# A change to a kernel

A Trainium2 kernel in raw Bass. Each change is traced through the code before it is run; then its result is given, and at the end why.

## The inputs

From the reference program:

~~~python
D_MODEL = 1024
BATCH = 1
SEQ = 512
DEPTH = 1
N_META = 16
BLOCK = 128
META_PAD = BLOCK - N_META
HEAD_DIM = 64
SB_HEADS = (D_MODEL // 2) // HEAD_DIM
RWKV_HEADS = (D_MODEL // 2) // HEAD_DIM
SB_WIDTH = SB_HEADS * HEAD_DIM
RWKV_WIDTH = RWKV_HEADS * HEAD_DIM
MIX_WIDTH = SB_WIDTH + RWKV_WIDTH
D_FF = 2816
W_LORA = 32
A_LORA = 32
G_LORA = 96
N_RWKV_COLS = 3 * RWKV_WIDTH + W_LORA + A_LORA + G_LORA
IN_COLS = 3 * SB_WIDTH + N_RWKV_COLS
RMS_EPS = 1e-6
LNX_EPS = 64e-5
GRID_W = 64
A_HEADS = 4
B_HEADS = 8
NA_ROWS_MAX = 8
NA_COLS = 16
C_HEADS = 8
C_KV_HEADS = 2
WINDOW = 128
T5_BUCKETS = 32
T5_MAX_DIST = 128
N_BRANCH = 3
BRANCH_W = 512
A_COLS = 3 * A_HEADS * 2 * HEAD_DIM
B_COLS = 3 * B_HEADS * HEAD_DIM
C_COLS = (C_HEADS + 2 * C_KV_HEADS) * HEAD_DIM
IN_COLS_2 = A_COLS + B_COLS + C_COLS
EPS = 1e-6
NEG = -1e30
_drawn_inputs = setup_inputs
def setup_inputs(seed=0):
    out = dict(first_inputs(seed))
    for name, value in second_inputs(seed + 1).items():
        if name != "x":
            out[name + "_2"] = value
    return out
def setup_inputs(seed=0):
    import zlib
    import numpy as np
    out = dict(_drawn_inputs(seed))
    spreads = {}
    factors = {'ffn1_norm': 4.651,
     'mix_norm': 2.909,
     'rwkv_w_up': 3.522,
     'rwkv_k_k': 20.167,
     'rwkv_k_a': 2.77,
     'rwkv_lnx_w': 21.291,
     'rwkv_lnx_b': 21.362,
     'ffn2_norm': 6.824,
     'lambda_q2_2': 4.614,
     'lambda_k2_2': 175.288,
     'subln_gain_2': 2.885,
     'sink_logits_2': 66.333,
     'norm_ffn2_2': 3.049}
    for name, (base, spread) in spreads.items():
        noise = np.random.default_rng([zlib.crc32(name.encode()), seed]).standard_normal(out[name].shape)
        drawn = base * np.exp(spread * noise) if base else spread * noise
        out[name] = __import__('jax').numpy.asarray(drawn.astype(out[name].dtype))
    for name, factor in factors.items():
        out[name] = (out[name] * factor).astype(out[name].dtype)
    return out
~~~

## The kernel

This version passes the check below. Parts that the changes do not touch are left out, as marked.

~~~python
import math
from contextlib import ExitStack
import numpy as np
# ... lines 4 to 9 stand in the diff
D = 1024
DT = D // 128
NM, SEQ = 16, 512
L = NM + SEQ
HALF = L // 2
DFF = 2816
FT = DFF // 128
HD = 64
# ... lines 18 to 20 left out
NH = 8
CH = 64
# ... lines 23 to 28 stand in the diff
def _vec_columns():
    at = 0
    for name, n in [("ffn1_norm", 8), ("mix_norm", 8), ("ffn2_norm", 8), ("final_norm", 8),
# ... lines 32 to 38 left out
NVEC = _vec_columns()
# ... lines 40 to 45 left out
C_COLMASK = C_RESET + L
NCONST = C_COLMASK + SEQ
# ... lines 48 to 84 left out
class Counter:
    def __init__(self, sem):
        self.sem, self.value = sem, 0
    def add(self, n):
        self.value += n
        return (self, self.value)
class Queue:
    def __init__(self, sem):
        self.counter, self.steps = Counter(sem), []
    def do(self, issue, *after):
        mark = self.counter.add(1)
        self.steps.append((after, issue, mark[0].sem, 1))
        return mark
    def dma(self, counter, issue, *after):
        mark = counter.add(16)
        self.steps.append((after, issue, counter.sem, 16))
        return mark
    def wait(self, *after):
        self.steps.append((after, None, None, 0))
    def last(self):
        return (self.counter, self.counter.value)
    def emit(self, eng):
        seen = {}
        for after, issue, sem, n in self.steps:
            for mark in after:
                if mark is None or mark[1] == 0:
                    continue
                counter, value = mark
                if seen.get(id(counter), 0) < value:
                    eng.wait_ge(counter.sem, value)
# ... lines 115 to 193 stand in the diff
            block.sync(lambda eng: sync.emit(eng))
            block.gpsimd(lambda eng: pool.emit(eng))
# ... lines 196 to 198 left out
        def pcols(pair, R, lo=0, hi=128):
            return PS[lo:hi, 2 * pair:2 * pair + 2, 0:HALF] if R is FULL else PS[lo:hi, 2 * pair, 0:SEQ]
        def tcols(t, R):
            return t.rearrange("p (a b) -> p a b", a=2) if R is FULL else t[:, NM:L]
        def spans(pair, R, lo=0, hi=128):
            if R is FULL:
# ... lines 205 to 227 stand in the diff
        loaded = sync.dma(s_load, lambda e: e.dma_start(X[:, :, NM:L], dram["x_real"]))
        for q in compute:
# ... lines 230 to 297 stand in the diff
                    dst[0:n, i, :], PS[0:n, bank, 0:cols], ACT.Copy), mark)
# ... lines 299 to 331 stand in the diff
                ACT.Copy), done, *rfree)
            pairs.give(pair, copied)
            t, tfree = tmp_ring.take()
# ... lines 335 to 337 left out
            mixed = dve.do(lambda e: e.scalar_tensor_tensor(
                out=dst, in0=TMP[0:rows, t, :], scalar=mu, in1=RAW[0:rows, r, 1:L + 1],
                op0=ALU.mult, op1=ALU.add), diff)
            raw_ring.give(r, mixed)
# ... lines 342 to 360 stand in the diff
        sp_free, at_free = [], []
        def stick_breaking(h, sp_free, at_free):
            lo = HD * (h % 2)
# ... lines 364 to 439 left out
        for h in range(NH):
            sp_free, at_free = stick_breaking(h, sp_free, at_free)
# ... lines 442 to 462 stand in the diff
            lora = pool.dma(s_lora, lambda e, q=q, name=name, r0=r0, r1=r1: e.dma_start(
                LORA[r0:r1, q, :], dram[name]), pe.last(), act.last(), dve.last(), pool.last())
        pairs = Ring(4)
# ... lines 466 to 472 left out
            def issue(e):
                for a in range(2):
                    last = e.matmul(PS[:, 2 * pair + a, 0:HALF], lhs, rhs[:, a * HALF:(a + 1) * HALF],
                                    start=True, stop=True)
                return last
            return pair, pe.do(issue, *after, *free)
        done_tile = None
        for c in range(4):
            cols = slice(128 * c, 128 * c + 128)
            pair, u = wide(LORA[0:32, 0, cols], WA[0:32, :], lora, tanh)
            sig = act.do(lambda e, c=c, pair=pair: e.activation(
# ... lines 484 to 521 left out
            done_tile = dve.do(lambda e, c=c: e.tensor_tensor(Rr[:, c, :], Rr[:, c, :], DEC[:, c, :],
                                                              ALU.mult))
        RHO, CHI = Rr, Kk
# ... lines 525 to 544 stand in the diff
        dve.do(lambda e: e.memset(ST[:, 0, :], 0.0))
        pairs = Ring(3)
        singles = Ring(2)
        blocks = [(a, n, [(o, min(CH, n - o)) for o in range(0, n, CH)]) for a, n in TOK]
        state = 0
# ... lines 550 to 556 stand in the diff
                        zeroed, *block_end)
            def scores(left, w, *after):
                pair, free = pairs.take()
# ... lines 560 to 566 left out
            def masked(dst, pair, mask, done):
                m = dve.do(lambda e: e.tensor_tensor(
                    dst[0:n, :, 0:n], ps_wide(pair, n),
                    cst(mask, n, n).unsqueeze(1).broadcast_to([n, 8, n]), ALU.mult), done, *block_end)
                pairs.give(pair, m)
# ... lines 572 to 578 stand in the diff
                cst("rw_first_u", n, n).unsqueeze(1).broadcast_to([n, 8, n]), ALU.mult), nt)
            eye = cst("ident", n, n).unsqueeze(1).broadcast_to([n, 8, n])
            ti = dve.do(lambda e: e.tensor_tensor(TI[0:n, :, 0:n], TI[0:n, :, 0:n], eye, ALU.add), ti)
# ... lines 582 to 591 left out
                def issue(e, src=src, pair=pair):
                    for p in range(4):
                        last = e.transpose(PS[0:n, 2 * pair, 128 * p:128 * p + 128], src[:, p, tok],
                                           cst("ident"))
                    return last
# ... lines 597 to 602 left out
            def issue(e, pair=pair):
                for h in range(NH):
                    last = e.matmul(PS[0:n, 2 * pair, h * HD:(h + 1) * HD], XT[0:n, h, 0:n],
                                    VT[0:n, h * HD:(h + 1) * HD], start=True, stop=True)
                return last
# ... lines 608 to 611 left out
            for b in [x for x in LEVELS if x < n]:
# ... lines 613 to 618 left out
                    def issue(e):
                        for h in range(NH):
                            last = e.matmul(PS[0:n, 2 * pair + h // 4, 128 * (h % 4):128 * (h % 4) + n],
                                            lhs[0:n, h, 0:n], rhs[0:n, h, 0:n], start=True, stop=True)
                        return last
# ... lines 624 to 630 left out
                ti = dve.do(lambda e, pt=pt: e.tensor_tensor(TI[0:n, :, 0:n], TI[0:n, :, 0:n],
# ... lines 632 to 645 left out
                def issue(e, bank=bank, rows=rows, S0=S0, t0=t0, C=C):
                    for p in range(4):
                        last = e.matmul(PS[rows, 6 + bank, 128 * p:128 * p + 128], KAPPA[:, p, t0:t0 + C],
                                        S0[:, 128 * p:128 * p + 128], start=True, stop=True)
                    return last
# ... lines 651 to 655 left out
                def issue(e, bank=bank, rows=rows):
                    for h in range(NH):
                        last = e.matmul(PS[rows, 6 + bank, h * HD:(h + 1) * HD], UI[rows, h, rows],
                                        RS[rows, h * HD:(h + 1) * HD], start=True, stop=True)
                    return last
# ... lines 661 to 698 left out
        for a, n, chunks in blocks:
            state, block_end = rwkv_block(a, n, chunks, state, block_end)
# ... lines 701 to 710 stand in the diff
            pair, s1 = wide(cst("pair_ones"), yt)
            mean = act.do(lambda e, i=i, pair=pair: e.activation(v2(MEAN[:, i, :]), two(pair), ACT.Copy,
                                                                 scale=1.0 / HD), s1, *free)
# ... lines 714 to 724 left out
            t2 = dve.do(lambda e, i=i, c=c: e.scalar_tensor_tensor(
                out=CEN[:, i, :], in0=CEN[:, i, :], scalar=vec("lnx_b", c), in1=BONUS[:, c, :],
                op0=ALU.add, op1=ALU.add), t1)
            pair, gate = wide(LORA[0:96, 2, 128 * c:128 * c + 128], XG[0:96, :], g_in, lora)
            fin = dve.do(lambda e, i=i, yt=yt, pair=pair: e.tensor_tensor(
# ... lines 730 to 765 stand in the diff
        small = pool.dma(s_small, lambda e: e.dma_start(WIN[0:12, :], dram["window_mask"]))
        pair, free = pairs.take()
        pair2, free2 = pairs.take()
        def issue(e, banks=(2 * pair, 2 * pair + 1, 2 * pair2)):
            for i, b in enumerate(banks):
                w = min(512, NREL - 512 * i)
                last = e.matmul(PS[0:12, b, 0:w], TAB[0:32, :], HOT[0:32, 512 * i:512 * i + w],
                                start=True, stop=True)
            return last
        done = pe.do(issue, small, *free, *free2)
        for i, b in enumerate((2 * pair, 2 * pair + 1, 2 * pair2)):
            w = min(512, NREL - 512 * i)
            rows = dve.do(lambda e, i=i, b=b, w=w: e.tensor_copy(
                ROWS[0:12, 0, 512 * i:512 * i + w], PS[0:12, b, 0:w]), done)
        pairs.give(pair, rows)
        pairs.give(pair2, rows)
# ... lines 782 to 796 stand in the diff
        pair, free = pairs.take()
        done = pe.do(lambda e, pair=pair: e.matmul(PS[:, 2 * pair, 0:2], cst("ones", 64), SM[0:64, 0:2],
                                                   start=True, stop=True), l1, l2, *free)
        lam_e = act.do(lambda e, pair=pair: e.activation(SM[:, 2:4], PS[:, 2 * pair, 0:2], ACT.Exp), done)
        pairs.give(pair, lam_e)
        lam = dve.do(lambda e: e.scalar_tensor_tensor(out=SM[:, 4:5], in0=SM[:, 3:4], scalar=-lam_init,
# ... lines 803 to 818 stand in the diff
        wide_ring = Ring(3)
        out_ring = Ring(2)
        p_ring, pt_ring, st_ring = Ring(NP), Ring(2), Ring(4)
        hank_ring, bias_ring = Ring(1), Ring(2)
        def probabilities(q_ap, segments, bias_of, bias_ready, sink=None):
            total = sum(k.shape[1] for k in segments)
# ... lines 825 to 828 left out
            def issue(e):
                at = 0
# ... lines 831 to 859 left out
            def issue(e):
                last = e.transpose(PS[0:NM, 2 * pair + 1, 0:128], P[:, pi, 0:NM], cst("ident"))
                for i in range(n - 1):
                    last = e.transpose(PS[:, 2 * pair, 128 * i:128 * i + 128],
                                       P[:, pi, NM + 128 * i:NM + 128 * i + 128], cst("ident"))
                return last
# ... lines 866 to 886 left out
        s_hank = Counter(sem("s_hank"))
        s_rpb = [Counter(sem(f"s_rpb{i}")) for i in range(2)]
# ... lines 889 to 941 left out
        for h in range(NH):
# ... lines 943 to 957 left out
            for i in range(4):
                q0 = NM + 128 * i
                _, first, last, total = where[i]
# ... lines 961 to 969 left out
                p, s, r, inv, _, used = probabilities(q_ap, ks, bt[:, 0:total], [c1, c2],
                                                      sink=SINK[:, h:h + 1])
                scaled = dve.do(lambda e, p=p, r=r, total=total: e.tensor_scalar(
                    P[:, p, 0:total], P[:, p, 0:total], r, None, ALU.mult), inv)
# ... lines 974 to 987 stand in the diff
            pair, free = pairs.take()
            done = pe.do(lambda e, t=t, pair=pair: e.matmul(PS[:, 2 * pair, 0:SEQ], cst("ones"), TMP[:, t, 0:SEQ],
# ... lines 990 to 993 left out
            rec = dve.do(lambda e, t=t: e.reciprocal(TMP[:, t, 0:SEQ], TMP[:, t, 0:SEQ]), root)
            yn = dve.do(lambda e, h=h, t=t: e.scalar_tensor_tensor(
# ... lines 996 to 1036 stand in the diff
    return np.ascontiguousarray(w.reshape(k // 128, 128, m // width, width).transpose(2, 1, 0, 3)
                                .reshape(m // width, 128, k // 128 * width))
# ... lines 1039 to 1044 left out
def layout(i):
# ... lines 1046 to 1060 left out
    mu = i["rwkv_mu"][0]
# ... lines 1062 to 1073 left out
    for n in ("1", "2"):
        w = i[f"w_ffn{n}_in_2"][0]
        a[f"ffn{n}_gate_2"], a[f"ffn{n}_up_2"] = tiles_of(w[:, :DFF]), tiles_of(w[:, DFF:])
# ... lines 1077 to 1083 stand in the diff
        a[n + "_q"], a[n + "_k"] = tiles_of(w[:, at:at + 512]), tiles_of(w[:, at + 512:at + 1024])
        a[n + "_v"] = moving_tiles(w[:, at + 1024:at + 1536])
    a["c_q"] = tiles_of(w[:, 3072:3584])
    k0, k1 = w[:, 3584:3648], w[:, 3648:3712]
    a["c_k"] = tiles_of(np.concatenate([k0, k0, k1, k1], axis=1))
    a["c_v"] = tiles_of(w[:, 3712:3840])
    a["t5_table_2"] = i["t5_table_2"]
    a["sinks"] = i["sink_logits_2"][0]
    a["w_gate_2"] = np.concatenate([tiles_of(x) for x in i["w_gate_2"][0]])
    a["w_branch_2"] = np.concatenate([tiles_of(x) for x in i["w_branch_2"][0]])
    rpb = np.pad(i["natten_rpb_2"][0], ((0, 0), (0, 0), (48, 49)))
    rows = np.stack([rpb[:, :, 63 - c:127 - c] for c in range(64)], axis=1)
# ... lines 1096 to 1098 left out
def kernel(**inputs):
# ... lines 1100 to 1103 left out
    dram = {k: nc.dram_tensor(f"in_{k}", v.shape, F32, kind="ExternalInput").ap() for k, v in arrays.items()}
# ... lines 1105 to 1109 left out
~~~

## The check

Each version is built for the chip and then run in the instruction-level simulator with its race detector on. The run must end, and the outputs must be finite and agree with the reference within bounds. A version can fail by a data race, a semaphore race, a deadlock, NaN or inf, wrong values, a read of memory that it has not written, or a refusal by the build. The simulator fills memory that was never written with NaN and refuses most reads of bytes that still belong to an earlier tile. The race detector takes semaphore waits and drains, with what follows from them, as order. Queue order serves between TensorE's matmuls and transposes, except in the row-tile case below; on another engine it does not order a compute instruction's write after an earlier compute instruction's read, whatever the distance. It also counts as data races, when nothing orders them, two engines on one PSUM bank and 32-partition quadrant, reads included; two matmuls from different row tiles of one tiling mode into one bank and quadrant; and two Pool instructions in which different Q7 cores both read or both write the same 16 partitions, the cores being counted from each operand's start partition. A wait on an engine's compute instruction covers its earlier compute instructions. Most reads of SBUF or PSUM bytes last written under another tensor's name are refused, padding included.

## Change 1, to the kernel above

~~~diff
--- before.py
+++ after.py
@@ -4,6 +4,7 @@
 import concourse.bass as bass
 from concourse import mybir
 F32 = mybir.dt.float32
+F32R = mybir.dt.float32r
 ALU = mybir.AluOpType
 ACT = mybir.ActivationFunctionType
 AX = mybir.AxisListType
@@ -23,6 +24,7 @@
 WINDOW = 128
 TOK = [(0, NM)] + [(NM + 128 * i, 128) for i in range(SEQ // 128)]
 FULL, REAL = "all tokens", "real tokens"
+NR, NSPLIT = 4, 3
 SLOT = 1024
 NREL = L + SEQ - 1
 VECS = {}
@@ -115,79 +117,127 @@
                     seen[id(counter)] = value
             if issue is not None:
                 issue(eng).then_inc(sem, n)
+class Real:
+    def __init__(self, t):
+        self.t = t
+    def __getitem__(self, at):
+        return self.t[at[0], at[1].start - NM:at[1].stop - NM]
+def weight_plan(dram):
+    plan = []
+    def some(name, n):
+        for i in range(n):
+            plan.append(((name, i), dram[name][i]))
+    def swiglu(gate, up, down):
+        for m in range(FT):
+            plan.append(((gate, m), dram[gate][m]))
+            plan.append(((up, m), dram[up][m]))
+        for m in range(DT):
+            for a in range(0, DFF, SLOT):
+                plan.append(((down, m, a), dram[down][m][:, a:min(a + SLOT, DFF)]))
+    swiglu("ffn1_gate", "ffn1_up", "ffn1_down")
+    for name, n in (("in_q", 4), ("in_k", 4), ("in_v", 4), ("in_rkv", 12), ("in_wag", 2), ("w_out", DT)):
+        some(name, n)
+    swiglu("ffn2_gate", "ffn2_up", "ffn2_down")
+    swiglu("ffn1_gate_2", "ffn1_up_2", "ffn1_down_2")
+    for name, n in (("a_q", 4), ("a_k", 4), ("a_v", 4), ("b_q", 4), ("b_k", 4), ("b_v", 4),
+                    ("c_q", 4), ("c_k", 2), ("c_v", 1)):
+        some(name, n)
+    for m in range(DT):
+        for b in range(3):
+            plan.append((("w_gate_2", b * DT + m), dram["w_gate_2"][b * DT + m]))
+            plan.append((("w_branch_2", b * DT + m), dram["w_branch_2"][b * DT + m]))
+    some("w_out_2", DT)
+    swiglu("ffn2_gate_2", "ffn2_up_2", "ffn2_down_2")
+    return plan
 class Ring:
     def __init__(self, n):
         self.n, self.next, self.free = n, 0, [()] * n
     def take(self):
         i = self.next
         self.next = (i + 1) % self.n
-        return i, self.free[i]
+        free, self.free[i] = self.free[i], None
+        assert free is not None, "taken twice"
+        return i, free
     def give(self, i, *marks):
         self.free[i] = marks
 def build(nc, dram, out, stop=None):
     ctx = ExitStack()
     with ctx:
-        def sb(name, shape):
-            return ctx.enter_context(nc.sbuf_tensor(name, shape, F32))
         def sem(name):
             return ctx.enter_context(nc.semaphore(name))
-        NS = 9
-        X = sb("X", [128, DT, L])
-        N = sb("N", [128, DT, L])
-        W = sb("W", [128, NS, SLOT])
-        CST = sb("CST", [128, NCONST])
-        VEC = sb("VEC", [128, NVEC])
-        RT = sb("RT", [128, L])
-        TMP = sb("TMP", [128, 3, L])
-        SM = sb("SM", [128, 64])
-        ENDS = sb("ENDS", [128, 4, 1 + SEQ // CH])
-        EPSV = sb("EPSV", [128, 2])
-        ARENA_COLS = 29800
-        AR = sb("AR", [128, ARENA_COLS])
+        base = -(-nc.sbuf_base // 32) * 32
+        total_cols = (nc.sbuf_usable_end - base) // 4
+        at_col = [0]
+        names = set()
+        def arena(name, *shape, dtype=F32):
+            n = int(np.prod(shape))
+            at = at_col[0]
+            at_col[0] += -(-n // 8) * 8
+            assert at_col[0] <= total_cols, (name, at_col[0], total_cols)
+            while name in names:
+                name += "_"
+            names.add(name)
+            t = nc.alloc_sbuf_tensor_at(name, [128, *shape], dtype, offset=base + 4 * at)
+            return t[tuple(slice(None) for _ in range(len(shape) + 1))]
+        X = arena("X", DT, L)
+        WR = arena("WR", NR, SLOT)
+        WH = arena("WH", NSPLIT, SLOT, dtype=F32R)
+        WL = arena("WL", NSPLIT, SLOT, dtype=F32R)
+        CST = arena("CST", NCONST)
+        VEC = arena("VEC", NVEC)
+        RT = arena("RT", L)
+        TMP = arena("TMP", 4, L)
+        SM = arena("SM", 64)
+        ENDS = arena("ENDS", 4, 1 + SEQ // CH)
+        EPSV = arena("EPSV", 2)
+        AT_N = at_col[0]
+        NH_ = arena("NHI", DT, L, dtype=F32R)
+        NL_ = arena("NLO", DT, L, dtype=F32R)
+        AT_ARENA = at_col[0]
         PS = ctx.enter_context(nc.psum_tensor("PS", [128, 8, 512], F32))
         bias_rows = nc.dram_tensor("bias_rows", [2, 12, NREL], F32).ap()
         pe, act, dve, pool, sync = (Queue(sem(n)) for n in
                                     ("s_pe", "s_act", "s_dve", "s_pool", "s_sync"))
         compute = [pe, act, dve, pool]
-        slot_counter = [Counter(sem(f"s_w{i}")) for i in range(NS)]
+        slot_counter = [Counter(sem(f"s_w{i}")) for i in range(NR)]
         s_load = Counter(sem("s_load"))
         s_small = Counter(sem("s_small"))
         s_rows = Counter(sem("s_rows"))
         s_out = Counter(sem("s_out"))
-        arena_at = [0]
-        def arena(*shape):
-            n = int(np.prod(shape))
-            at = arena_at[0]
-            arena_at[0] += n
-            assert arena_at[0] <= ARENA_COLS, arena_at[0]
-            v = AR[:, at:at + n]
-            if len(shape) == 2:
-                v = v.rearrange("p (a b) -> p a b", a=shape[0])
-            if len(shape) == 3:
-                v = v.rearrange("p (a b c) -> p a b c", a=shape[0], b=shape[1])
-            return v
         def phase():
             marks = [q.last() for q in compute]
             for q in compute:
                 q.wait(*marks)
-            arena_at[0] = 0
+            at_col[0] = AT_ARENA
         def cst(name, rows=128, cols=128):
             return CST[0:rows, CONSTS[name]:CONSTS[name] + cols]
         def vec(name, i=0, lo=0, hi=128):
             return VEC[lo:hi, VECS[name] + i:VECS[name] + i + 1]
-        units, unit_done = [], []
-        def weight(view):
-            i = len(units)
-            units.append(view)
-            counter = slot_counter[i % NS]
-            return W[:, i % NS, 0:view.shape[1]], counter.add(16)
+        plan = weight_plan(dram)
+        unit_done, split_done = [], []
+        def split(hi, lo, src, *after):
+            rounded = act.do(lambda e: e.activation(hi, src, ACT.Copy), *after)
+            return dve.do(lambda e: e.tensor_tensor(lo, src, hi.bitcast(F32), ALU.subtract), rounded)
+        def split_unit(i):
+            w = plan[i][1].shape[1]
+            arrived = slot_counter[i % NR].add(16)
+            free = unit_done[i - NSPLIT] if i >= NSPLIT else None
+            split_done.append(split(WH[:, i % NSPLIT, 0:w], WL[:, i % NSPLIT, 0:w], WR[:, i % NR, 0:w],
+                                    arrived, free))
+        def weight(name):
+            i = len(unit_done)
+            assert plan[i][0] == name, (plan[i][0], name)
+            while len(split_done) < min(i + NSPLIT, len(plan)):
+                split_unit(len(split_done))
+            w = plan[i][1].shape[1]
+            return WH[:, i % NSPLIT, 0:w], WL[:, i % NSPLIT, 0:w], split_done[i]
         def weight_used(mark):
             unit_done.append(mark)
         def finish():
-            for i, view in enumerate(units):
-                after = (unit_done[i - NS],) if i >= NS else ()
-                sync.dma(Counter(slot_counter[i % NS].sem), lambda e, i=i, view=view: e.dma_start(
-                    W[:, i % NS, 0:view.shape[1]], view), *after)
+            for i, (_, view) in enumerate(plan[:len(split_done)]):
+                after = (split_done[i - NR],) if i >= NR else ()
+                sync.dma(Counter(slot_counter[i % NR].sem), lambda e, i=i, view=view: e.dma_start(
+                    WR[:, i % NR, 0:view.shape[1]], view), *after)
             stored = sync.dma(s_out, lambda e: e.dma_start(out, X[:, :, NM:L]), *[q.last() for q in compute])
             sync.wait(stored, (s_rows, s_rows.value))
             block = ctx.enter_context(nc.Block())
@@ -205,23 +255,32 @@
                 return [(PS[lo:hi, 2 * pair + a, 0:HALF], a * HALF, (a + 1) * HALF) for a in range(2)]
             return [(PS[lo:hi, 2 * pair, 0:SEQ], NM, L)]
         pairs = Ring(4)
-        def product(parts, src, R, ready=(), rows=128, keep_weights=False):
+        def three(e, out, left, right, start, stop):
+            e.matmul(out, left[0], right[0], start=start, stop=False)
+            e.matmul(out, left[0], right[1], start=False, stop=False)
+            return e.matmul(out, left[1], right[0], start=False, stop=stop)
+        def product(parts, src, R, ready=None):
             pair, free = pairs.take()
-            kt, total = 0, sum(v.shape[1] // rows for v in parts)
+            kt, total = 0, sum(n for _, n in parts)
             mark = None
-            for v in parts:
-                w, arrived = weight(v)
-                n = v.shape[1] // rows
-                def issue(e, w=w, n=n, kt=kt):
+            for name, n in parts:
+                wh, wl, halves = weight(name)
+                waits = [halves, *free] + [ready(k) for k in range(kt, kt + n) if ready]
+                def issue(e, wh=wh, wl=wl, n=n, kt=kt):
                     for k in range(n):
-                        for bank, a, b in spans(pair, R, 0, rows):
-                            last = e.matmul(bank, w[:, k * rows:(k + 1) * rows], src(kt + k)[:, a:b],
-                                            start=(kt + k == 0), stop=(kt + k == total - 1))
+                        hi, lo = src(kt + k)
+                        cols = slice(k * 128, k * 128 + 128)
+                        first, end = kt + k == 0, kt + k == total - 1
+                        for w, x in ((wh, hi), (wh, lo), (wl, hi)):
+                            for bank, a, b in spans(pair, R):
+                                last = e.matmul(bank, w[:, cols], x[:, a:b], start=(first and w is wh and x is hi),
+                                                stop=(end and w is wl))
                     return last
-                mark = pe.do(issue, arrived, *free, *ready)
+                mark = pe.do(issue, *waits)
                 weight_used(mark)
                 kt += n
             return pair, mark
+        NORM = lambda k: (NH_[:, k, :], NL_[:, k, :])
         sync.dma(s_load, lambda e: e.dma_start(CST[:, :], dram["consts"]))
         sync.dma(s_load, lambda e: e.dma_start(VEC[:, :], dram["vecs"]))
         sync.dma(s_load, lambda e: e.dma_start(X[:, :, 0:NM], dram["meta_1"]))
@@ -230,68 +289,84 @@
             q.wait(loaded)
         dve.do(lambda e: e.memset(EPSV[:, 0:1], EPS))
         eps_set = dve.do(lambda e: e.memset(EPSV[:, 1:2], LNX_EPS))
-        tmp_ring = Ring(3)
-        def norm(gain, R, dst, after=()):
+        tmp_ring = Ring(4)
+        def norm_stats(R):
             pair, free = pairs.take()
             for k in range(DT):
                 t, tfree = tmp_ring.take()
                 squared = act.do(lambda e, k=k, t=t: e.activation(
-                    tcols(TMP[:, t, :], R), tcols(X[:, k, :], R), ACT.Square), *tfree, *after)
+                    tcols(TMP[:, t, :], R), tcols(X[:, k, :], R), ACT.Square), *tfree)
                 def issue(e, k=k, t=t):
                     for bank, a, b in spans(pair, R):
                         last = e.matmul(bank, cst("ones"), TMP[:, t, a:b], start=(k == 0), stop=(k == DT - 1))
                     return last
                 summed = pe.do(issue, squared, *free)
                 tmp_ring.give(t, summed)
-            rooted = act.do(lambda e: e.activation(tcols(RT[:, :], R), pcols(pair, R), ACT.Sqrt,
-                                                   bias=EPSV[:, 0:1], scale=1.0 / D), summed, eps_set, *after)
+            rooted = act.do(lambda e: e.activation(tcols(RT, R), pcols(pair, R), ACT.Sqrt,
+                                                   bias=EPSV[:, 0:1], scale=1.0 / D), summed, eps_set)
             pairs.give(pair, rooted)
-            inverted = dve.do(lambda e: e.reciprocal(tcols(RT[:, :], R), tcols(RT[:, :], R)), rooted)
+            return dve.do(lambda e: e.reciprocal(tcols(RT, R), tcols(RT, R)), rooted)
+        def normed(gain, k, R, dst, inverted):
+            return dve.do(lambda e: e.scalar_tensor_tensor(
+                out=tcols(dst, R), in0=tcols(X[:, k, :], R), scalar=vec(gain, k), in1=tcols(RT, R),
+                op0=ALU.mult, op1=ALU.mult), inverted)
+        def norm_halves(gain, R, inverted):
             marks = []
             for k in range(DT):
-                marks.append(dve.do(lambda e, k=k: e.scalar_tensor_tensor(
-                    out=tcols(dst[:, k, :], R), in0=tcols(X[:, k, :], R), scalar=vec(gain, k),
-                    in1=tcols(RT[:, :], R), op0=ALU.mult, op1=ALU.mult), inverted))
+                t, tfree = tmp_ring.take()
+                n = dve.do(lambda e, k=k, t=t: e.scalar_tensor_tensor(
+                    out=tcols(TMP[:, t, :], R), in0=tcols(X[:, k, :], R), scalar=vec(gain, k),
+                    in1=tcols(RT, R), op0=ALU.mult, op1=ALU.mult), inverted, *tfree)
+                marks.append(split(tcols(NH_[:, k, :], R), tcols(NL_[:, k, :], R), tcols(TMP[:, t, :], R), n))
+                tmp_ring.give(t, marks[-1])
             return marks
+        def norm_in_place(gain, R):
+            inverted = norm_stats(R)
+            for k in range(DT):
+                normed(gain, k, R, X[:, k, :], inverted)
         def swiglu(gain, R, w_gate, w_up, w_down):
             phase()
-            H = arena(FT, L)
-            normed = norm(gain, R, N)
+            HH, HL = arena("HH", FT, L, dtype=F32R), arena("HL", FT, L, dtype=F32R)
+            n = norm_halves(gain, R, norm_stats(R))
             made = []
             for m in range(FT):
-                gate, gate_done = product([w_gate[m]], lambda k: N[:, k, :], R, [normed[-1]])
-                up, up_done = product([w_up[m]], lambda k: N[:, k, :], R)
+                gate, gate_done = product([((w_gate, m), DT)], NORM, R, lambda k: n[k])
+                up, up_done = product([((w_up, m), DT)], NORM, R)
                 t, tfree = tmp_ring.take()
-                silu = act.do(lambda e, t=t, gate=gate: e.activation(
-                    tcols(TMP[:, t, :], R), pcols(gate, R), ACT.Silu), gate_done, *tfree)
+                tt = tcols(TMP[:, t, :], R)
+                silu = act.do(lambda e, tt=tt, gate=gate: e.activation(tt, pcols(gate, R), ACT.Silu),
+                              gate_done, *tfree)
                 pairs.give(gate, silu)
-                h = dve.do(lambda e, m=m, t=t, up=up: e.tensor_tensor(
-                    tcols(H[:, m, :], R), tcols(TMP[:, t, :], R), pcols(up, R), ALU.mult), silu, up_done)
+                h = dve.do(lambda e, tt=tt, up=up: e.tensor_tensor(tt, tt, pcols(up, R), ALU.mult),
+                           silu, up_done)
                 pairs.give(up, h)
-                tmp_ring.give(t, h)
-                made.append(h)
+                halves = split(tcols(HH[:, m, :], R), tcols(HL[:, m, :], R), tt, h)
+                tmp_ring.give(t, halves)
+                made.append(halves)
             for m in range(DT):
-                down, done = product([w_down[m][:, a:min(a + SLOT, DFF)] for a in range(0, DFF, SLOT)],
-                                     lambda k: H[:, k, :], R, [made[-1]])
+                down, done = product([((w_down, m, a), (min(a + SLOT, DFF) - a) // 128)
+                                      for a in range(0, DFF, SLOT)],
+                                     lambda k: (HH[:, k, :], HL[:, k, :]), R, lambda k: made[k])
                 added = dve.do(lambda e, m=m, down=down: e.scalar_tensor_tensor(
                     out=tcols(X[:, m, :], R), in0=pcols(down, R), scalar=0.5, in1=tcols(X[:, m, :], R),
                     op0=ALU.mult, op1=ALU.add), done)
                 pairs.give(down, added)
-        def token_major(w_units, dst, cols, ready, scale_cols=512):
+        def token_major(name, dst, cols):
             per = SLOT // cols
             taken = [pairs.take() for _ in range(3)]
             banks = [2 * taken[i // 2][0] + i % 2 for i in range(5)]
-            for u, view in enumerate(w_units):
-                w, arrived = weight(view)
-                def issue(e, u=u, w=w):
+            for u in range(DT // per):
+                wh, wl, halves = weight((name, u))
+                def issue(e, u=u, wh=wh, wl=wl):
                     for k in range(per):
+                        kt = u * per + k
+                        c = slice(k * cols, (k + 1) * cols)
                         for (a, n), bank in zip(TOK, banks):
-                            kt = u * per + k
-                            last = e.matmul(PS[0:n, bank, 0:cols], N[:, kt, a:a + n],
-                                            w[:, k * cols:(k + 1) * cols],
-                                            start=(kt == 0), stop=(kt == DT - 1))
+                            last = three(e, PS[:, bank, 0:cols],
+                                         (NH_[:, kt, a:a + 128], NL_[:, kt, a:a + 128]),
+                                         (wh[:, c], wl[:, c]), kt == 0, kt == DT - 1)
                     return last
-                mark = pe.do(issue, arrived, ready, *[x for _, free in taken for x in free])
+                mark = pe.do(issue, halves, *[x for _, free in taken for x in free])
                 weight_used(mark)
             for i, ((a, n), bank) in enumerate(zip(TOK, banks)):
                 copied = act.do(lambda e, i=i, n=n, bank=bank: e.activation(
@@ -299,33 +374,34 @@
             for p, _ in taken:
                 pairs.give(p, copied)
             return copied
-        def feature_major(views, dst, first, ready, scale=1.0, R=FULL):
-            for i, view in enumerate(views):
-                pair, done = product([view], lambda k: N[:, k, :], R, [ready])
+        def feature_major(name, tiles, dst, first, scale=1.0):
+            for i in range(tiles):
+                pair, done = product([((name, i), DT)], NORM, FULL)
                 copied = act.do(lambda e, i=i, pair=pair: e.activation(
-                    tcols(dst[:, first + i, :], R), pcols(pair, R), ACT.Copy, scale=scale), done)
+                    tcols(dst[:, first + i, :], FULL), pcols(pair, FULL), ACT.Copy, scale=scale), done)
                 pairs.give(pair, copied)
             return copied
-        swiglu("ffn1_norm", FULL, dram["ffn1_gate"], dram["ffn1_up"], dram["ffn1_down"])
+        swiglu("ffn1_norm", FULL, "ffn1_gate", "ffn1_up", "ffn1_down")
         if stop == "ffn1":
             return finish()
         phase()
-        Y = arena(DT, L)
-        keep = arena_at[0]
-        QK = arena(8, L)
-        V = arena(5, 512)
-        RKV = arena(12, L)
-        WA = arena(L)
-        XG = arena(L)
-        RAW = arena(2, L + 1)
-        n_ready = norm("mix_norm", FULL, N)[-1]
-        feature_major(dram["in_q"], QK, 0, n_ready, scale=HD ** -0.5)
-        qk_ready = feature_major(dram["in_k"], QK, 4, n_ready)
-        v_ready = token_major(dram["in_v"], V, 512, n_ready)
+        Y = arena("Y", DT, L)
+        keep = at_col[0]
+        QK = arena("QK", 8, L)
+        V = arena("V", 5, 512)
+        RKV = arena("RKV", 12, L)
+        WA = arena("WA", L)
+        XG = arena("XG", L)
+        after_xg = at_col[0]
+        RAW = arena("RAW", 2, L + 1)
+        pe.wait(norm_halves("mix_norm", FULL, norm_stats(FULL))[-1])
+        feature_major("in_q", 4, QK, 0, scale=HD ** -0.5)
+        feature_major("in_k", 4, QK, 4)
+        token_major("in_v", V, 512)
         raw_ring = Ring(2)
         raw_zeroed = dve.do(lambda e: e.memset(RAW[:, :, 0:1], 0.0))
-        def shifted(view, rows, mu, dst):
-            pair, done = product([view], lambda k: N[:, k, :], FULL, [n_ready], rows=rows)
+        def shifted(name, rows, mu, dst):
+            pair, done = product([(name, DT)], NORM, FULL)
             r, rfree = raw_ring.take()
             copied = act.do(lambda e: e.activation(
                 RAW[0:rows, r, 1:L + 1].rearrange("p (a b) -> p a b", a=2), pcols(pair, FULL, 0, rows),
@@ -342,19 +418,21 @@
             tmp_ring.give(t, mixed)
             return mixed
         for i in range(12):
-            shifted(dram["in_rkv"][i], 128, vec("mu", i), RKV[:, i, :])
-        shifted(dram["in_wa"], 64, vec("mu_wa", 0, 0, 64), WA[0:64, :])
-        mixed = shifted(dram["in_g"], 96, vec("mu_g", 0, 0, 96), XG[0:96, :])
+            shifted(("in_rkv", i), 128, vec("mu", i), RKV[:, i, :])
+        shifted(("in_wag", 0), 64, vec("mu_wa", 0, 0, 64), WA[0:64, :])
+        mixed = shifted(("in_wag", 1), 96, vec("mu_g", 0, 0, 96), XG[0:96, :])
         if stop == "proj":
             return finish()
         phase()
-        arena_at[0] = keep + 8 * L + 5 * 512 + 12 * L + 2 * L
-        SP = arena(5, SEQ)
-        SPM = arena(NM)
-        AT = arena(5, SEQ)
-        ATM = arena(NM)
-        ABS = arena(2, SEQ)
-        LN = arena(2, SEQ)
+        at_col[0] = AT_N
+        SP = arena("SP", 5, SEQ)
+        SPM = arena("SPM", NM)
+        AT = arena("AT", 5, SEQ)
+        ATM = arena("ATM", NM)
+        assert at_col[0] <= AT_ARENA
+        at_col[0] = after_xg
+        ABS = arena("ABS", 2, SEQ)
+        LN = arena("LN", 2, SEQ)
         banks = Ring(8)
         ABSR, LNR = Ring(2), Ring(2)
         tiles = [(0, NM, 0, NM)] + [(j, n, max(a, NM), L - max(a, NM)) for j, (a, n) in enumerate(TOK)]
@@ -442,21 +520,19 @@
         if stop == "sb":
             return finish()
         phase()
-        arena_at[0] = keep
-        KAPPA = arena(4, L)
-        BETA = arena(4, L)
-        LORA = arena(3, 512)
-        NT = arena(8, 128)
-        assert arena_at[0] <= keep + 8 * L + 5 * 512
-        arena_at[0] = keep + 8 * L + 5 * 512
-        RKV = arena(12, L)
-        WA = arena(L)
-        XG = arena(L)
-        after_xg = arena_at[0]
-        BONUS = arena(4, L)
-        after_bonus = arena_at[0]
-        DEC = arena(4, L)
-        T = arena(6, L)
+        at_col[0] = keep
+        KAPPA = arena("KAPPA", 4, L)
+        BETA = arena("BETA", 4, L)
+        LORA = arena("LORA", 3, 512)
+        NT = arena("NT", 8, 128)
+        assert at_col[0] <= keep + 8 * L + 5 * 512
+        at_col[0] = after_xg
+        BONUS = arena("BONUS", 4, L)
+        after_bonus = at_col[0]
+        at_col[0] = AT_N
+        DEC = arena("DEC", 4, L)
+        T = arena("T", 6, L)
+        assert at_col[0] <= AT_ARENA
         Rr, Kk, Vv = RKV[:, 0:4, :], RKV[:, 4:8, :], RKV[:, 8:12, :]
         s_lora = s_small
         for q, (name, r0, r1) in enumerate([("w_up", 0, 32), ("a_up", 32, 64), ("g_up", 0, 96)]):
@@ -525,20 +601,19 @@
         if stop == "rwprep":
             return finish()
         phase()
-        arena_at[0] = after_bonus
-        PADS = arena(24, 128)
-        PAD = PADS.rearrange("p (w a e) n -> p w a e n", w=3, a=4)
-        TI = arena(8, 128)
-        NF = N[:, :, :].rearrange("p a b -> p (a b)")
-        UI, PM, XT, LT = (NF[:, 1024 * i:1024 * i + 1024].rearrange("p (h n) -> p h n", n=128)
-                          for i in range(4))
-        BM, XM = (arena(8, 128), arena(8, 128))
-        BT, CT, VT = (arena(512) for _ in range(3))
+        at_col[0] = AT_N
+        PADS = arena("PADS", 16, 128)
+        PAD = PADS.rearrange("p (w a e) n -> p w a e n", w=2, a=4)
+        TI, UI, PM, XT, LT, XM = (arena(x, 8, 128) for x in ("TI", "UI", "PM", "XT", "LT", "XM"))
+        assert at_col[0] <= AT_ARENA
+        at_col[0] = after_bonus
+        BM = arena("BM", 8, 128)
+        BT, CT, VT = (arena(x, 512) for x in ("BT", "CT", "VT"))
         VH = WA[:, 0:512]
-        RS = arena(512)
-        SA = arena(512)
+        RS = arena("RS", 512)
+        SA = arena("SA", 512)
         ST = TMP[:, 0:2, 0:512]
-        STT = arena(512)
+        STT = TMP[:, 3, 0:512]
         PC = TMP[:, 2, 0:512].rearrange("p (a n) -> p a n", a=4)
         ps_wide = lambda pair, n: PS[0:n, 2 * pair:2 * pair + 2, :].rearrange("p a (b n) -> p (a b) n", b=4)[:, :, 0:n]
         zeroed = pool.do(lambda e: e.memset(PADS[:, :, :], 0.0))
@@ -550,7 +625,7 @@
         block_end = ()
         def rwkv_block(a, n, chunks, state, block_end):
             tok = slice(a, a + n)
-            for w, src in enumerate((KAPPA, RHO, BETA)):
+            for w, src in enumerate((KAPPA, RHO)):
                 for e2 in range(2):
                     padded = pool.do(lambda e, w=w, src=src, e2=e2: e.tensor_copy(
                         PAD[64 * e2:64 * e2 + 64, w, :, e2, 0:n], src[64 * e2:64 * e2 + 64, :, tok]),
@@ -572,7 +647,14 @@
                 return m
             pair, done = scores(BETA, 0, padded)
             nt = masked(NT, pair, "rw_neg_strict", done)
-            pair, done = scores(KAPPA, 2)
+            pair, free = pairs.take()
+            def issue_first(e, pair=pair):
+                for h in range(NH):
+                    last = e.matmul(PS[0:n, 2 * pair + h // 4, 128 * (h % 4):128 * (h % 4) + n],
+                                    PAD[:, 0, h // 2, h % 2, 0:n], BETA[:, h // 2, tok],
+                                    start=True, stop=True)
+                return last
+            done = pe.do(issue_first, padded, *free)
             ti = masked(TI, pair, "rw_first_t", done)
             ui = dve.do(lambda e: e.tensor_tensor(
                 UI[0:n, :, 0:n], NT[0:n, :, 0:n],
@@ -701,10 +783,11 @@
         if stop == "rwkv":
             return finish()
         phase()
-        arena_at[0] = after_bonus
-        CEN, SQ2, MEAN = arena(2, L), arena(2, L), arena(2, L)
+        at_col[0] = after_bonus
+        CEN, SQ2, MEAN = (arena(x, 2, L) for x in ("CEN", "SQ2", "MEAN"))
         pairs = Ring(4)
         r3 = Ring(2)
+        y_halves = [split(NH_[:, c, :], NL_[:, c, :], Y[:, c, :]) for c in range(4)] + [None] * 4
         for c in range(4):
             i, free = r3.take()
             yt = Y[:, 4 + c, :]
@@ -730,36 +813,37 @@
                 v2(yt), v2(CEN[:, i, :]), two(pair), ALU.mult), t2, gate)
             pairs.give(pair, fin)
             r3.give(i, fin)
+            y_halves[4 + c] = split(NH_[:, 4 + c, :], NL_[:, 4 + c, :], Y[:, 4 + c, :], fin)
         for m in range(DT):
-            pair, done = product([dram["w_out"][m]], lambda k: Y[:, k, :], FULL, [fin])
+            pair, done = product([(("w_out", m), DT)], NORM, FULL, lambda k: y_halves[k])
             added = dve.do(lambda e, m=m, pair=pair: e.tensor_tensor(
                 v2(X[:, m, :]), two(pair), v2(X[:, m, :]), ALU.add), done)
             pairs.give(pair, added)
         if stop == "mix1":
             return finish()
-        swiglu("ffn2_norm", FULL, dram["ffn2_gate"], dram["ffn2_up"], dram["ffn2_down"])
+        swiglu("ffn2_norm", FULL, "ffn2_gate", "ffn2_up", "ffn2_down")
         phase()
-        normed = norm("final_norm", REAL, X)
+        norm_in_place("final_norm", REAL)
         met = pool.dma(s_small, lambda e: e.dma_start(X[:, :, 0:NM], dram["meta_2"]),
                        pe.last(), act.last(), dve.last())
         for q in compute:
             q.wait(met)
         if stop == "block1":
             return finish()
-        swiglu("norm_ffn1_2", FULL, dram["ffn1_gate_2"], dram["ffn1_up_2"], dram["ffn1_down_2"])
+        swiglu("norm_ffn1_2", FULL, "ffn1_gate_2", "ffn1_up_2", "ffn1_down_2")
         if stop == "ffn1_2":
             return finish()
         phase()
-        QK2 = arena(22, L)
-        VA = arena(5, 512)
-        VB = arena(5, 512)
-        VC = arena(5, 128)
-        after_v = arena_at[0]
-        n_ready = norm("norm_mix_2", FULL, N)[-1]
-        ROWS = arena(2, NREL)
-        HOT = arena(NREL)
-        TAB = arena(12)
-        WIN = arena(NREL)
+        QK2 = arena("QK2", 22, L)
+        VA = arena("VA", 5, 512)
+        VB = arena("VB", 5, 512)
+        VC = arena("VC", 5, 128)
+        after_v = at_col[0]
+        pe.wait(norm_halves("norm_mix_2", FULL, norm_stats(FULL))[-1])
+        ROWS = arena("ROWS", 2, NREL)
+        HOT = arena("HOT", NREL)
+        TAB = arena("TAB", 12)
+        WIN = arena("WIN", NREL)
         free_now = [q.last() for q in compute]
         pool.dma(s_small, lambda e: e.dma_start(HOT[0:32, :], dram["bucket_onehot"]), *free_now)
         pool.dma(s_small, lambda e: e.dma_start(TAB[0:32, :], dram["t5_table_2"]))
@@ -782,15 +866,13 @@
         rows = dve.do(lambda e: e.tensor_tensor(ROWS[0:12, 1, :], ROWS[0:12, 0, :], WIN[0:12, :], ALU.add), rows)
         rows_out = pool.dma(s_rows, lambda e: e.dma_start(
             bias_rows.rearrange("w h n -> h w n"), ROWS[0:12, :, :]), rows)
-        feature_major(dram["a_q"], QK2, 0, n_ready, scale=HD ** -0.5)
-        feature_major(dram["a_k"], QK2, 4, n_ready)
-        token_major(dram["a_v"], VA, 512, n_ready)
-        feature_major(dram["b_q"], QK2, 8, n_ready, scale=HD ** -0.5)
-        feature_major(dram["b_k"], QK2, 12, n_ready)
-        token_major(dram["b_v"], VB, 512, n_ready)
-        feature_major(dram["c_q"], QK2, 16, n_ready, scale=HD ** -0.5)
-        feature_major(dram["c_k"], QK2, 20, n_ready)
-        token_major(dram["c_v"], VC, 128, n_ready)
+        for x, at, v in (("a", 0, VA), ("b", 8, VB)):
+            feature_major(x + "_q", 4, QK2, at, scale=HD ** -0.5)
+            feature_major(x + "_k", 4, QK2, at + 4)
+            token_major(x + "_v", v, 512)
+        feature_major("c_q", 4, QK2, 16, scale=HD ** -0.5)
+        feature_major("c_k", 2, QK2, 20)
+        token_major("c_v", VC, 128)
         lam_init = 0.8 - 0.6 * math.exp(-0.3 * 0)
         l1 = dve.do(lambda e: e.tensor_tensor(SM[0:64, 0:1], vec("lq1", 0, 0, 64), vec("lk1", 0, 0, 64), ALU.mult))
         l2 = dve.do(lambda e: e.tensor_tensor(SM[0:64, 1:2], vec("lq2", 0, 0, 64), vec("lk2", 0, 0, 64), ALU.mult))
@@ -803,16 +885,16 @@
                                                       in1=SM[:, 2:3], op0=ALU.add, op1=ALU.subtract), lam_e)
         gain08 = dve.do(lambda e: e.tensor_scalar(SM[:, 5:6], vec("subln"), 1.0 - lam_init, None, ALU.mult))
         phase()
-        arena_at[0] = after_v
-        Y2 = arena(8, SEQ)
-        Y2C = arena(4, SEQ)
+        at_col[0] = after_v
+        Y2 = arena("Y2", 12, SEQ)
+        at_col[0] = AT_N
         NP = 3
-        P = arena(NP, L)
-        PT = arena(2, 640)
-        HANK = arena(912)
-        BIAS = arena(2, 912)
+        P = arena("P", NP, L)
+        PT = arena("PT", 2, 640)
+        HANK = arena("HANK", 912)
+        BIAS = arena("BIAS", 2, 912)
+        assert at_col[0] <= AT_ARENA
         SINK = SM[:, 8:16]
-        W2 = SM
         sinks = pool.dma(s_small, lambda e: e.dma_start(SINK, bass.AP(tensor=dram["sinks"].tensor, offset=0, ap=[[0, 128], [1, 8]])), rows_out)
         for q in compute:
             q.wait(sinks)
@@ -974,14 +1056,19 @@
                 st_ring.give(s, scaled)
                 weighted_values(p, total, [0] + [1 + x for x in range(first, last + 1)],
                                 lambda t, n, g=g: VC[0:n, t, HD * g:HD * g + HD],
-                                lo, HD, Y2C[lo:lo + HD, h // 2, 128 * i:128 * i + 128], scaled)
+                                lo, HD, Y2[lo:lo + HD, 8 + h // 2, 128 * i:128 * i + 128], scaled)
             bias_ring.give(b, used)
         if stop == "att2":
             return finish()
         phase()
-        MERGED = QK2[:, 0:8, NM:L]
+        YH = arena("YH", 12, SEQ, dtype=F32R)
+        MH, ML = arena("MH", DT, SEQ, dtype=F32R), arena("ML", DT, SEQ, dtype=F32R)
+        assert at_col[0] <= after_v
+        at_col[0] = after_v
+        YL = arena("YL", 12, SEQ, dtype=F32R)
         pairs = Ring(4)
-        yn = None
+        n2 = norm_halves("norm_mix_2", REAL, None)
+        y_halves = [None] * 4 + [split(YH[:, k, :], YL[:, k, :], Y2[:, k, :]) for k in range(4, 12)]
         for h in range(4):
             t, tfree = tmp_ring.take()
             sq = act.do(lambda e, h=h, t=t: e.activation(TMP[:, t, 0:SEQ], Y2[:, h, :], ACT.Square), *tfree)
@@ -996,41 +1083,41 @@
                 out=Y2[:, h, :], in0=Y2[:, h, :], scalar=SM[:, 5:6], in1=TMP[:, t, 0:SEQ],
                 op0=ALU.mult, op1=ALU.mult), rec, gain08)
             tmp_ring.give(t, yn)
+            y_halves[h] = split(YH[:, h, :], YL[:, h, :], Y2[:, h, :], yn)
+        YH4, YL4 = (lambda k: Real(YH[:, k, :])), (lambda k: Real(YL[:, k, :]))
+        merged = []
         for m in range(DT):
+            total = None
             for b in range(3):
-                gate, gate_done = product([dram["w_gate_2"][b * DT + m]], lambda k: N[:, k, :], REAL)
-                src = (lambda k: Y2[:, k, :], lambda k: Y2[:, 4 + k, :], lambda k: Y2C[:, k, :])[b]
-                br, free = pairs.take()
-                w, arrived = weight(dram["w_branch_2"][b * DT + m])
-                def issue(e, w=w, br=br, src=src):
-                    for k in range(4):
-                        last = e.matmul(PS[:, 2 * br, 0:SEQ], w[:, 128 * k:128 * k + 128], src(k),
-                                        start=(k == 0), stop=(k == 3))
-                    return last
-                br_done = pe.do(issue, arrived, yn, *free)
-                weight_used(br_done)
+                gate, gate_done = product([(("w_gate_2", b * DT + m), DT)], NORM, REAL, lambda k: n2[k])
+                br, br_done = product([(("w_branch_2", b * DT + m), 4)],
+                                      lambda k, b=b: (YH4(4 * b + k), YL4(4 * b + k)), REAL,
+                                      lambda k, b=b: y_halves[4 * b + k])
                 t, tfree = tmp_ring.take()
-                sig = act.do(lambda e, t=t, gate=gate: e.activation(TMP[:, t, 0:SEQ], PS[:, 2 * gate, 0:SEQ],
-                                                                    ACT.Sigmoid), gate_done, *tfree)
+                tt = TMP[:, t, 0:SEQ]
+                sig = act.do(lambda e, tt=tt, gate=gate: e.activation(tt, PS[:, 2 * gate, 0:SEQ],
+                                                                      ACT.Sigmoid), gate_done, *tfree)
                 pairs.give(gate, sig)
-                dst = MERGED[:, m, :] if b == 0 else TMP[:, t, 0:SEQ]
-                prod = dve.do(lambda e, t=t, br=br, dst=dst: e.tensor_tensor(
-                    dst, TMP[:, t, 0:SEQ], PS[:, 2 * br, 0:SEQ], ALU.mult), sig, br_done)
+                prod = dve.do(lambda e, tt=tt, br=br: e.tensor_tensor(tt, tt, PS[:, 2 * br, 0:SEQ], ALU.mult),
+                              sig, br_done)
                 pairs.give(br, prod)
                 if b > 0:
-                    prod = dve.do(lambda e, m=m, t=t: e.tensor_tensor(
-                        MERGED[:, m, :], MERGED[:, m, :], TMP[:, t, 0:SEQ], ALU.add), prod)
-                tmp_ring.give(t, prod)
+                    prod = dve.do(lambda e, tt=tt, total=total: e.tensor_tensor(tt, tt, total, ALU.add), prod)
+                    tmp_ring.give(total_at, prod)
+                total, total_at = tt, t
+            merged.append(split(MH[:, m, :], ML[:, m, :], total, prod))
+            tmp_ring.give(total_at, merged[-1])
         for m in range(DT):
-            pair, done = product([dram["w_out_2"][m]], lambda k: QK2[:, k, :], REAL, [prod])
+            pair, done = product([(("w_out_2", m), DT)], lambda k: (Real(MH[:, k, :]), Real(ML[:, k, :])),
+                                 REAL, lambda k: merged[k])
             added = dve.do(lambda e, m=m, pair=pair: e.tensor_tensor(
                 X[:, m, NM:L], PS[:, 2 * pair, 0:SEQ], X[:, m, NM:L], ALU.add), done)
             pairs.give(pair, added)
         if stop == "mix2":
             return finish()
-        swiglu("norm_ffn2_2", REAL, dram["ffn2_gate_2"], dram["ffn2_up_2"], dram["ffn2_down_2"])
+        swiglu("norm_ffn2_2", REAL, "ffn2_gate_2", "ffn2_up_2", "ffn2_down_2")
         phase()
-        normed = norm("final_norm_2", REAL, X)
+        norm_in_place("final_norm_2", REAL)
         finish()
 def tiles_of(w, width=128):
     k, m = w.shape
@@ -1077,7 +1164,8 @@
     w = i["w_in"][0]
     a["in_q"], a["in_k"], a["in_v"] = tiles_of(w[:, :512]), tiles_of(w[:, 512:1024]), moving_tiles(w[:, 1024:1536])
     a["in_rkv"] = tiles_of(w[:, 1536:3072])
-    a["in_wa"], a["in_g"] = tiles_of(w[:, 3072:3136], 64)[0], tiles_of(w[:, 3136:], 96)[0]
+    none = np.zeros((D, 64), np.float32)
+    a["in_wag"] = tiles_of(np.concatenate([w[:, 3072:3136], none, w[:, 3136:], none[:, :32]], axis=1))
     a["w_up"], a["a_up"], a["g_up"] = i["rwkv_w_up"][0], i["rwkv_a_up"][0], i["rwkv_g_up"][0]
     w = i["w_in_2"][0]
     for n, at in (("a", 0), ("b", 1536)):
~~~

### Trace

1. The diff in order.
- `F32R`; `NR, NSPLIT = 4, 3`.
- `Real`, `weight_plan`; `Ring.take` asserts a slot was given back.
- `arena` makes named tensors at fixed offsets; raw weights WR[4], halves WH/WL[3], halves NH_/NL_ replace N; TMP has 4 slots.
- `split`, `split_unit`, `weight`, `finish`: slot semaphores, act and dve marks.
- `product`, `token_major`: three F32R matmuls; token_major writes all 128 rows.
- `norm_*`, `swiglu`, `feature_major`, `shifted`.
- Arena layouts of stick-breaking, rwprep, rwkv; PADS drops BETA; STT goes to TMP slot 3.
- `y_halves`; Y2 takes in Y2C; YH/YL/MH/ML; the merge loop.
- `in_wag` layout.

2. Can WR, WH or WL be overwritten early? At `weight` 0, splits 0, 1, 2 are queued; the first three have `free` None. At `weight` 1, split 3 takes WH slot 0 and waits `unit_done[0]`, which exists. At a middle i, split i+2 waits `unit_done[i-1]`. At the last units `min(i + NSPLIT, len(plan))` stops the loop. The WL write on dve waits `rounded`, whose act instruction had waited for `free`. DMA 4 into WR slot 0 waits `split_done[0]`, a dve mark that follows both readers. The slot semaphore then goes 16 to 32 only after its wait for 16 was met. No overwrite and no semaphore race.

3. Can this cycle? Every mark taken by a compute queue belongs to a step queued earlier in the program, except weight arrivals. DMA i on sync waits split i-4, which needs DMA i-4 and product i-7. Sync's earlier steps printed are the initial loads. Indices only fall, so no cycle.

4. Does the plan's order match? Swiglu: gate m, up m, then down (m, 0), (m, 1024), (m, 2048) with 8, 8, 6 blocks, total 22. in_q 4, in_k 4, in_v DT//2 = 4, in_rkv 12, in_wag 2, w_out 8. Then a and b with 4, 4, 4, and c with 4, 2, 1 (cols 128, per 8). The merge asks gate then branch for each m, b. Branch width is 512, so n = 4. All agree.

5. Accumulation flags: `start` holds only for first k, wh with hi; (wl, hi) has `w is wh` false. `stop` falls on wl. FULL visits two banks, each started once. In `token_major`, `three` starts once per bank, and five banks are distinct. Tile 0 reads NH_ columns 0:128 and the last reads 400:528, inside L = 528. Rows 16:128 of tile 0's bank are extra, and the copy takes 0:n. The three pairs' free marks are waited. The Trainium skill's PSUM page gives one bank 512 fp32 and clears per bank and quadrant, which this fits.

6. Are the halves ordered before PE? `halves` is a dve mark whose instruction waited for act's rounding. A FULL gate product waits n[0] to n[7]; feature_major relies on `pe.wait(norm_halves(...)[-1])`, whose last dve mark covers earlier ones. Down waits made[k] per k. The in-place `tt` product waits silu and up_done, and act rereads it after h. REAL norms write columns 16:528 and REAL spans read only those. Operands are SBUF F32R, written by act or dve as F32R; M = 128 everywhere.

7. Could `taken twice` fire? In the merge, b = 0 takes slot 0, b = 1 takes 1 and gives 0, b = 2 takes 2 and gives 1, and the final split gives 2. Gate and branch pairs are given inside each b. token_major gives its three pairs. Norm, swiglu and shifted give theirs. Rings in omitted lines are not shown.

8. Names: does a phase read bytes last written under another tensor's name? RKV, WA and XG are now allocated once and not remade in rwprep. KAPPA + BETA + LORA + NT = 2112 + 2112 + 1536 + 1024 = 6784, exactly QK + V = 4224 + 2560. BONUS starts at after_xg, over dead RAW/ABS/LN. DEC + T = 5280 of 8448 columns at AT_N; SP to ATM is 5152; PADS plus six = 2048 + 6144 = 8192. DEC was already overlaid by the old PADS. NH_ is rewritten under its own name before each product phase.

9. PAD index 2 is gone. `issue_first` computes PADkappa.T @ BETA; the zero half of PAD selects the head, so out[i, j] is kappa_i dot beta_j, as the KAPPA-left form gave. It waits `padded` and `free`. STT in TMP slot 3 is clear of ST (0:2) and PC (2); the phase barrier closed tmp users. Other uses of `w = 2` would lie in omitted lines.

10. YL starts at after_v, exactly where Y2 starts. Is Y2 clobbered? Each split reads Y2[:, k] on act, then dve writes YL[:, k] at the same addresses after `rounded`, element for element, reading Y2 itself. Chunks 4 to 11 go first and touch no other k. Chunks 0 to 3 are split only after `yn`, and nothing rereads Y2 later. YH + MH + ML = 6144 + 8192 = 14336, under after_v = 17376. Safe.

11. `norm_halves("norm_mix_2", REAL, None)` reuses RT and X. X is not written between, and printed code writes RT only in `norm_stats`. `emit` skips a None mark. The phase waits cover NH_ against the P/PT readers.

12. Space. Fixed part without CST and VEC: 4224 + 4096 + 6144 + 528 + 2112 + 64 + 40 + 8 + 8448 = 25664 columns. Swiglu adds 44*528 = 23232, total 48896. Rwkv adds after_bonus 20512 + 1024 + 1536 + 1024 = 24096, total 49760. The attention tables end at 21552 and Y2 at 23520. The old kernel used 49678 plus the same CST and VEC. The peak is thus 72 columns (288 bytes) higher, since the new figures hold 10 columns of rounding in `ENDS` and `EPSV`. NCONST is in omitted lines, so the total cannot be formed.

13. `in_wag`: 64 + 64 zeros + 96 + 32 zeros = 256 columns, two tiles; `pcols(pair, FULL, 0, rows)` takes rows 64 and 96 as before. `Real` shifts 16:528 to 0:512. Branch index 4*b + k matches Y2[8 + h//2] for c. hi plus lo keeps the three leading product terms, so the precision loss is only lo times lo.

14. Nothing certain was found. The riskiest new access is YL laid over Y2, closed by `ALU.subtract), rounded)` with equal k. What remains is the small space growth, the F32R rules and the ring assert over omitted lines. The forecast is a pass.

Verdict before the run: it passes the check (chance of passing: 80 in 100).

### Result

The version passed the check.

## Why change 1 passed

A near version read memory that it had not written, or went out of bounds:

~~~text
RuntimeError: Attempt to read data for sbuf tensor WA__82 (id: 39) accessed memory that's potentially conflicting with
  - WA_68 (line 180, 
~~~

From that version to this one:

~~~diff
--- before.py
+++ after.py
@@ -393,4 +393,5 @@
         WA = arena("WA", L)
         XG = arena("XG", L)
+        after_xg = at_col[0]
         RAW = arena("RAW", 2, L + 1)
         pe.wait(norm_halves("mix_norm", FULL, norm_stats(FULL))[-1])
@@ -421,5 +422,4 @@
         shifted(("in_wag", 0), 64, vec("mu_wa", 0, 0, 64), WA[0:64, :])
         mixed = shifted(("in_wag", 1), 96, vec("mu_g", 0, 0, 96), XG[0:96, :])
-        after_xg = at_col[0]
         if stop == "proj":
             return finish()
@@ -527,9 +527,5 @@
         NT = arena("NT", 8, 128)
         assert at_col[0] <= keep + 8 * L + 5 * 512
-        at_col[0] = keep + 8 * L + 5 * 512
-        RKV = arena("RKV", 12, L)
-        WA = arena("WA", L)
-        XG = arena("XG", L)
-        after_xg = at_col[0]
+        at_col[0] = after_xg
         BONUS = arena("BONUS", 4, L)
         after_bonus = at_col[0]
~~~

The place most easily broken is the handover of `RKV`, `WA` and `XG` from the projection phase to rwprep. `shifted(...)` writes them, and rwprep reads them, for instance in `wide(LORA[0:32, 0, cols], WA[0:32, :], lora, tanh)`.

Each `arena(...)` call now makes a separate named tensor, adding `_` when the name is taken. A second call at the same columns is therefore another tensor over the same bytes. The check refuses most reads of bytes last written under another tensor's name.

The near version set `at_col[0] = keep + 8 * L + 5 * 512` and made the three again. That address is the old one, since `QK` and `V` take 4224 + 2560 = 6784 columns. The values were in place, but the name was new. Its message sets `WA__82` against `WA_68`: likely the second `WA`, named `WA_`, read over bytes written as the first.

This version keeps the first handles and resumes with `at_col[0] = after_xg`. That column is recorded right after `XG` and before `RAW`, so `BONUS` starts past the live tensors and lies only over dead scratch.

The rest holds by marks: a split waits `unit_done[i - NSPLIT]`, a load waits `split_done[i - NR]`, and a product waits for its halves.

On a chip. No chip run of this version is shown, and a pass in the simulator leaves that open.

The trace in hindsight. The forecast was right. Step 8 decided it: "RKV, WA and XG are now allocated once and not remade in rwprep", which is the difference from the near version. The recounts agree: 25664 fixed columns, 48896 for swiglu, 49760 at the rwkv peak, and 49678 before, each without `CST` and `VEC`; the new figures hold 10 columns of rounding in `ENDS` and `EPSV`, so 72 columns more.

Step 13's "the precision loss is only lo times lo" is unproved; the pass shows only that the error is within bounds.

Step 12 could not form the total because `NCONST` is left out. Steps 7 and 9 leave other ring and `w = 2` uses to omitted lines. The pass settles space, the build's acceptance of `F32R` operands and the ring assert.

To carry over. When views of one arena tensor become separately named tensors, check that every buffer live across a phase keeps its first handle. This checker allows a second allocation at the same address, as `YL` over `Y2` shows, but it refuses most reads through the second name of bytes written under the first, even though the bytes are right.
